# A change to a kernel

A Trainium2 kernel in Tile. Each change is traced through the code before it is run; then its result is given, and at the end why.

## The inputs

From the reference program:

~~~python
D_MODEL = 1024
BATCH = 1
SEQ = 1024
DEPTH = 1
N_HEADS = 8
N_KV_HEADS = 2
HEAD_DIM = 64
ATTN_WIDTH = N_HEADS * HEAD_DIM
KV_WIDTH = N_KV_HEADS * HEAD_DIM
WINDOW = 128
ATTN_BLOCK = 128
CONV_CH = 512
CONV_WIDTH = 31
Q_END = ATTN_WIDTH
K_END = Q_END + KV_WIDTH
V_END = K_END + KV_WIDTH
CONV_END = V_END + 2 * CONV_CH
IN_WIDTH = CONV_END + 2 * D_MODEL
N_EXPERTS = 32
TOP_K = 4
D_EXPERT = D_MODEL
SWIGLU_ALPHA = 1.702
SWIGLU_LIMIT = 7.0
MOE_BLOCK = 128
LN_EPS = 1e-5
DEEPNORM_ALPHA = (2 * DEPTH) ** 0.25
DEEPNORM_BETA = (8 * DEPTH) ** -0.25
kernel_name = "hybrid_swa_sink_conformer_moe_deepnorm"
_drawn_inputs = setup_inputs
def setup_inputs(seed: int = 0) -> dict:
    key = jax.random.key(seed)
    ks = jax.random.split(key, 24)
    def nrm(k, shape, scale):
        return jax.random.normal(k, shape, jnp.float32) * scale
    x = nrm(ks[0], (BATCH, SEQ, D_MODEL), 1.0)
    col_scale = jnp.ones((IN_WIDTH,), jnp.float32).at[K_END:V_END].set(DEEPNORM_BETA)
    w_in = nrm(ks[1], (DEPTH, D_MODEL, IN_WIDTH), D_MODEL ** -0.5) * col_scale
    b_in = nrm(ks[2], (DEPTH, IN_WIDTH), 0.02)
    attn_sinks = nrm(ks[3], (DEPTH, N_HEADS), 0.5)
    w_attn_br = nrm(ks[4], (DEPTH, ATTN_WIDTH, D_MODEL), ATTN_WIDTH ** -0.5 * DEEPNORM_BETA)
    conv_w = nrm(ks[5], (DEPTH, CONV_WIDTH, CONV_CH), CONV_WIDTH ** -0.5)
    conv_b = nrm(ks[6], (DEPTH, CONV_CH), 0.02)
    conv_ln_g = 1.0 + nrm(ks[7], (DEPTH, CONV_CH), 0.02)
    conv_ln_b = nrm(ks[8], (DEPTH, CONV_CH), 0.02)
    w_conv_br = nrm(ks[9], (DEPTH, CONV_CH, D_MODEL), CONV_CH ** -0.5 * DEEPNORM_BETA)
    b_conv_br = nrm(ks[10], (DEPTH, D_MODEL), 0.02)
    w_o = nrm(ks[11], (DEPTH, D_MODEL, D_MODEL), D_MODEL ** -0.5 * DEEPNORM_BETA)
    ln1_g = 1.0 + nrm(ks[12], (DEPTH, D_MODEL), 0.02)
    ln1_b = nrm(ks[13], (DEPTH, D_MODEL), 0.02)
    w_router = nrm(ks[14], (DEPTH, D_MODEL, N_EXPERTS), D_MODEL ** -0.5)
    b_router = nrm(ks[15], (DEPTH, N_EXPERTS), 0.01)
    w_up = nrm(ks[16], (DEPTH, N_EXPERTS, D_MODEL, 2 * D_EXPERT), D_MODEL ** -0.5)
    b_up = nrm(ks[17], (DEPTH, N_EXPERTS, 2 * D_EXPERT), 0.02)
    w_down = nrm(ks[18], (DEPTH, N_EXPERTS, D_EXPERT, D_MODEL), D_EXPERT ** -0.5 * DEEPNORM_BETA)
    b_down = nrm(ks[19], (DEPTH, N_EXPERTS, D_MODEL), 0.02)
    ln2_g = 1.0 + nrm(ks[20], (DEPTH, D_MODEL), 0.02)
    ln2_b = nrm(ks[21], (DEPTH, D_MODEL), 0.02)
    return {"x": x, "w_in": w_in, "b_in": b_in, "attn_sinks": attn_sinks, "w_attn_br": w_attn_br,
            "conv_w": conv_w, "conv_b": conv_b, "conv_ln_g": conv_ln_g, "conv_ln_b": conv_ln_b,
            "w_conv_br": w_conv_br, "b_conv_br": b_conv_br, "w_o": w_o, "ln1_g": ln1_g, "ln1_b": ln1_b,
            "w_router": w_router, "b_router": b_router, "w_up": w_up, "b_up": b_up,
            "w_down": w_down, "b_down": b_down, "ln2_g": ln2_g, "ln2_b": ln2_b}
def setup_inputs(seed=0):
    import zlib
    import numpy as np
    out = dict(_drawn_inputs(seed))
    spreads = {}
    factors = {'b_in': 5.049,
     'attn_sinks': 8.0,
     'conv_b': 5.464,
     'conv_ln_g': 7.29,
     'conv_ln_b': 8.0,
     'b_conv_br': 3.73,
     'b_router': 4.316,
     'b_up': 8.0,
     'b_down': 6.532,
     'ln2_g': 2.951,
     'ln2_b': 2.749}
    for name, (base, spread) in spreads.items():
        noise = np.random.default_rng([zlib.crc32(name.encode()), seed]).standard_normal(out[name].shape)
        drawn = base * np.exp(spread * noise) if base else spread * noise
        out[name] = jnp.asarray(drawn.astype(out[name].dtype))
    for name, factor in factors.items():
        out[name] = (out[name] * factor).astype(out[name].dtype)
    return out
~~~

## The kernel

This version passes the check below. Parts that the changes do not touch are left out, as marked.

~~~python
import math
from contextlib import ExitStack
import concourse.bass as bass
import concourse.tile as tile
from concourse import mybir
from concourse.masks import make_identity
from concourse._compat import with_exitstack
F32 = mybir.dt.float32
F32R = mybir.dt.float32r
BF16 = mybir.dt.bfloat16
I32 = mybir.dt.int32
U32 = mybir.dt.uint32
AF = mybir.ActivationFunctionType
ALU = mybir.AluOpType
AX = mybir.AxisListType
PSUM = bass.MemoryType.PSUM
DRAM = bass.MemoryType.DRAM
P = 128
S = 1024
D = 1024
NB = 8
KC = 8
NE = 32
TOPK = 4
CW = 31
PAD = CW - 1
Q_END, K_END, V_END, C_END = 512, 640, 768, 1792
ALPHA = 2.0 ** 0.25
EPS = 1e-5
NEG = -1e30
LIM = 7.0
SWA = 1.702
SIGC = float(1.0 / (1.0 + math.exp(-SWA * LIM)))
NPX = 64
NRAW = 6
NSPL = 5
CAPS = [320, 288, 256, 256, 256, 256, 192, 192, 192, 160, 160, 160, 160, 128, 128, 128,
        128, 128, 128, 128, 128, 128, 96, 96, 96, 64, 64, 64, 64, 64, 64, 64]
ORDER = [v for i in range(16) for v in (i, 31 - i)]
@with_exitstack
def kernel_body(ctx: ExitStack, tc: tile.TileContext, x, w_in, b_in, attn_sinks, w_attn_br,
                              conv_w, conv_b, conv_ln_g, conv_ln_b, w_conv_br, b_conv_br, w_o, ln1_g,
                              ln1_b, w_router, b_router, w_up, b_up, w_down, b_down, ln2_g, ln2_b, out,
                              dbg=None):
    nc = tc.nc
    x, w_in, b_in = x[0], w_in[0], b_in
    w_attn_br, w_conv_br, w_o = w_attn_br[0], w_conv_br[0], w_o[0]
    conv_w, w_router = conv_w[0], w_router[0]
    w_up, b_up, w_down, b_down = w_up[0], b_up[0], w_down[0], b_down[0]
    out = out[0]
    const = ctx.enter_context(tc.tile_pool(name="const", bufs=1))
    dram = ctx.enter_context(tc.tile_pool(name="dram", bufs=1, space=DRAM))
    ident = const.tile([P, P], F32, name="ident")
    make_identity(nc, ident)
    eps_t = const.tile([P, 1], F32, name="eps_t")
    nc.vector.memset(eps_t, EPS)
    hd = dram.tile([S, D], F32, name="hd")
    yd = dram.tile([S + P, D], F32, name="yd")
    xti = dram.tile([P, 2], I32, name="xti")
    xtf = dram.tile([P, 1], F32, name="xtf")
    def split(hi, lo, src):
        nc.scalar.activation(hi, src, AF.Copy)
        nc.vector.tensor_tensor(lo, src, hi.bitcast(F32), op=ALU.subtract)
    def mm3(o, ah, al, bh, bl, start, stop):
        nc.tensor.matmul(o, ah, bh, start=start, stop=False)
        nc.tensor.matmul(o, ah, bl, start=False, stop=False)
        nc.tensor.matmul(o, al, bh, start=False, stop=stop)
    with ExitStack() as dctx:
        dn = dctx.enter_context(tc.tile_pool(name="dn", bufs=1))
        wctx = ExitStack()
        wp = wctx.enter_context(tc.tile_pool(name="wp", bufs=2))
        ps = dctx.enter_context(tc.tile_pool(name="ps", bufs=1, space=PSUM))
        def slot(tag, name, dt=F32, shape=(P, S)):
            return dn.tile(list(shape), dt, name=name, tag=tag)
        def mmps(name):
            return ps.tile([P, 512], F32, name=name, tag="mm", bufs=3)
        xin = []
        for b in range(NB):
            t = slot(f"O{b}", f"xin{b}")
            nc.sync.dma_start(t, x[b * P:(b + 1) * P, :])
            xin.append(t)
            if b == 3:
# ... lines 83 to 89 left out
                srow = const.tile([1, 8], F32, name="srow")
                nc.scalar.dma_start(srow, attn_sinks)
        pcol = const.tile([P, 50], F32, name="pcol")
# ... lines 93 to 96 left out
        cw = const.tile([P, 4, CW], F32, name="cw")
# ... lines 98 to 101 left out
        sinks = const.tile([P, 8], F32, name="sinks")
        nc.gpsimd.partition_broadcast(sinks, srow)
        XH = [slot(f"X{k}", f"xh{k}", F32R) for k in range(KC)]
        XL = [slot(f"X{8 + k}", f"xl{k}", F32R) for k in range(KC)]
# ... lines 106 to 111 left out
        def tmp(name, shape=(P, S)):
            return wp.tile(list(shape), F32, name=name, tag="tmp", bufs=4)
        def load_w(name, *cols):
            raw = wp.tile([P, KC, P], F32, name="wraw" + name, tag="wraw")
            n = P // len(cols)
            for i, c0 in enumerate(cols):
                nc.sync.dma_start(raw[:, :, i * n:(i + 1) * n], w_in[:, c0:c0 + n].rearrange("(k p) n -> p k n", p=P))
            return split_w(raw, name)
        def split_w(raw, name):
            wh = wp.tile([P, KC, P], F32R, name="wh" + name, tag="wh")
            wl = wp.tile([P, KC, P], F32R, name="wl" + name, tag="wl")
            split(wh, wl, raw)
            return wh, wl
        def proj(name, *cols):
            wh, wl = load_w(name, *cols)
            o = []
            for h in range(2):
                t = mmps(f"{name}_{h}")
                for k in range(KC):
                    sl = slice(h * 512, (h + 1) * 512)
                    mm3(t, wh[:, k, :], wl[:, k, :], XH[k][:, sl], XL[k][:, sl], k == 0, k == KC - 1)
                o.append(t)
            return o
        A = []
        for c in range(4):
            a = slot(f"A{c}", f"a{c}", shape=(P, PAD + S))
            nc.gpsimd.memset(a[:, :PAD], 0.0)
            A.append(a)
        for c in range(4):
            sg = tmp(f"sg{c}")
            o = proj(f"ug{c}", V_END + 512 + c * P)
            for h in range(2):
# ... lines 144 to 148 left out
        Q = [slot(f"Q{c}", f"q{c}") for c in range(4)]
        KZ = [slot(f"Q{4 + g}", f"kz{g}") for g in range(2)]
        V = tmp("v")
        VT = slot("Q6", "vt", shape=(P, NB, P))
        nc.gpsimd.memset(KZ[0][64:128, :], 0.0)
        nc.gpsimd.memset(KZ[1][0:64, :], 0.0)
        bq = const.tile([P, 4], F32, name="bq")
# ... lines 156 to 158 left out
        swap = const.tile([P, P], F32, name="swapm")
# ... lines 160 to 176 left out
        for h in range(2):
            t = mmps(f"vT{h}")
            for i in range(4):
                nc.tensor.transpose(t[:, i * P:(i + 1) * P], V[:, (4 * h + i) * P:(4 * h + i + 1) * P], ident)
            nc.scalar.activation(VT[:, 4 * h:4 * h + 4, :], t.rearrange("p (b d) -> p b d", b=4), AF.Copy)
        mask = const.tile([P, 2 * P], F32, name="mask")
        nc.gpsimd.memset(mask, 0.0)
# ... lines 184 to 187 left out
        PT = slot("Q7", "pT", shape=(P, 2, 512))
        OH = [slot(f"O{c}", f"oh{c}", F32R) for c in range(4)]
        OL = [slot(f"O{4 + c}", f"ol{c}", F32R) for c in range(4)]
        for b in range(NB):
            nk = 1 if b == 0 else 2
            W = nk * P
# ... lines 194 to 196 left out
            for c in range(4):
                t = ps.tile([P, 2, 256], F32, name=f"s{b}{c}", tag="s", bufs=2)
# ... lines 199 to 202 left out
            mx = wp.tile([P, 8], F32, name=f"mx{b}", tag="mx")
            nm = wp.tile([P, 8], F32, name=f"nm{b}", tag="nm")
            es = wp.tile([P, 8], F32, name=f"es{b}", tag="es")
            dsum = wp.tile([P, 8], F32, name=f"dsum{b}", tag="dsum")
# ... lines 207 to 222 left out
            ot = ps.tile([P, 512], F32, name=f"o{b}", tag="o", bufs=1)
            for kc in range(nk):
                for g in range(2):
                    pt = ps.tile([P, 512], F32, name=f"pt{b}{kc}{g}", tag="pt", bufs=2)
# ... lines 227 to 235 left out
        C = [slot(f"C{c}", f"c{c}") for c in range(4)]
# ... lines 237 to 240 left out
        onesm = const.tile([P, P], F32, name="onesm")
        nc.vector.memset(onesm, 1.0 / 512.0)
        ZH = [slot(f"A{c}", f"zh{c}", F32R) for c in range(4)]
        ZL = []
# ... lines 245 to 271 left out
        M = [slot(f"Q{c}", f"m{c}") for c in range(KC)]
        for br in range(2):
            YH, YL = (OH, OL) if br == 0 else (ZH, ZL)
            for c in range(KC):
                cs = slice(c * P, (c + 1) * P)
                gt = tmp(f"gt{br}{c}")
                o = proj(f"gt{br}{c}", C_END + br * D + c * P)
                for h in range(2):
                    nc.scalar.activation(gt[:, h * 512:(h + 1) * 512], o[h], AF.Sigmoid, bias=bin_c(14 + br * 8 + c))
                raw = wp.tile([P, 4, P], F32, name=f"rbr{br}{c}", tag="wraw")
                if br == 0:
                    for g in range(2):
                        nc.sync.dma_start(raw[g * 64:(g + 1) * 64],
                                          w_attn_br[g * 256:(g + 1) * 256, cs].rearrange("(c p) n -> p c n", p=64))
                else:
                    nc.sync.dma_start(raw, w_conv_br[:, cs].rearrange("(c p) n -> p c n", p=P))
                wh = wp.tile([P, 4, P], F32R, name=f"whb{br}{c}", tag="wh")
                wl = wp.tile([P, 4, P], F32R, name=f"wlb{br}{c}", tag="wl")
                split(wh, wl, raw)
                for h in range(2):
                    sl = slice(h * 512, (h + 1) * 512)
# ... lines 293 to 302 left out
        wp = dctx.enter_context(tc.tile_pool(name="wp2", bufs=2, reuse_waits="tile"))
        rt = ctx.enter_context(tc.tile_pool(name="rt", bufs=1, side="right", reuse_waits="tile"))
        prt = rt.tile([P, 1], F32, name="prt")
        nc.gpsimd.iota(prt, pattern=[[0, 1]], base=0, channel_multiplier=1, allow_small_or_imprecise_dtypes=True)
        iota1 = rt.tile([P, 320], F32, name="iota1")
        nc.gpsimd.iota(iota1, pattern=[[1, 320]], base=1, channel_multiplier=0, allow_small_or_imprecise_dtypes=True)
        iota0 = rt.tile([P, NE], F32, name="iota0")
        nc.gpsimd.iota(iota0, pattern=[[1, NE]], base=0, channel_multiplier=0, allow_small_or_imprecise_dtypes=True)
        rev = rt.tile([64, NE], F32, name="rev")
        nc.gpsimd.iota(rev, pattern=[[-1, NE]], base=NE - 1, channel_multiplier=0, allow_small_or_imprecise_dtypes=True)
        ecol = rt.tile([64, 1], F32, name="ecol")
        nc.gpsimd.iota(ecol, pattern=[[0, 1]], base=0, channel_multiplier=1, allow_small_or_imprecise_dtypes=True)
        nc.gpsimd.tensor_scalar(ecol[32:64], ecol[32:64], -32.0, None, op0=ALU.add)
        trash = rt.tile([P, 2], F32, name="trash")
        nc.gpsimd.tensor_scalar(trash[:, 0:1], prt, float(S), None, op0=ALU.add)
        nc.gpsimd.tensor_scalar(trash[:, 1:2], prt, -1.0, -float(S), op0=ALU.mult, op1=ALU.add)
        g32 = rt.tile([P, 1], F32, name="g32")
        g64 = rt.tile([P, 1], F32, name="g64")
# ... lines 321 to 323 left out
        before = rt.tile([P, P], BF16, name="before")
        nc.gpsimd.memset(before, 1.0)
        nc.gpsimd.affine_select(before, before, pattern=[[1, P]], compare_op=ALU.is_gt, fill=0.0, base=0,
                                channel_multiplier=-1)
        onesb = rt.tile([P, P], BF16, name="onesb")
        nc.gpsimd.memset(onesb, 1.0)
        AUX = rt.tile([P, NB, NE, 8], BF16, name="AUX")
        nc.gpsimd.tensor_copy(AUX[:, :, :, 0], prt[:, :, None].to_broadcast([P, NB, NE]))
        for b in range(NB):
            nc.gpsimd.memset(AUX[:, b, :, 1], float(b * P))
        nc.gpsimd.memset(AUX[:, :, :, 2], 1.0)
        RMP = rt.tile([P, NB, NE], F32, name="RMP")
        ids = rt.tile([1, NE], I32, name="ids")
        nxi = rt.tile([1, 1], I32, name="nxi")
        capr = rt.tile([P, NE], F32, name="capr")
# ... lines 339 to 341 left out
        LG = []
        for i, ap in enumerate((ln1_g, ln1_b)):
            row = slot(f"C{i}", f"lrow{i}", shape=(1, D))
            nc.sync.dma_start(row, ap)
            bc = slot(f"A{i}", f"lbc{i}")
            nc.gpsimd.partition_broadcast(bc, row)
            LG.append(bc)
        WH, WL = [], []
        for k in range(KC):
            raw = wp.tile([P, D], F32, name=f"wo{k}", tag="wraw")
            nc.sync.dma_start(raw, w_o[k * P:(k + 1) * P, :])
            wh, wl = slot(f"X{k}", f"woh{k}", F32R), slot(f"X{8 + k}", f"wol{k}", F32R)
            split(wh, wl, raw)
            WH.append(wh)
            WL.append(wl)
# ... lines 357 to 359 left out
        brow = wp.tile([1, NE], F32, name="brow0", tag="brow0", bufs=1)
# ... lines 361 to 365 left out
        MSK = slot("A3", "MSK", BF16, (P, NB, NE))
        CM = wp.tile([P, NB + 1, NE], BF16, name="CM", tag="CM", bufs=1)
        RGT = slot("C3", "RGT", shape=(64, NB, P))
        for b in range(NB):
            hb = slot(f"O{b % 2}", f"hb{b}")
            nc.sync.dma_start(hb, x[b * P:(b + 1) * P, :])
            mh = wp.tile([P, KC, P], F32R, name=f"mh{b}", tag="wh")
            ml = wp.tile([P, KC, P], F32R, name=f"ml{b}", tag="wl")
            for k in range(KC):
                split(mh[:, k, :], ml[:, k, :], M[k][:, b * P:(b + 1) * P])
            st = wp.tile([P, 2, 6], F32, name=f"st{b}", tag="st")
            for h in range(2):
# ... lines 378 to 381 left out
                nc.vector.scalar_tensor_tensor(hb[:, sl], hb[:, sl], ALPHA, t, op0=ALU.mult, op1=ALU.add)
                nc.vector.bn_stats(st[:, h, :], hb[:, sl])
            mv = wp.tile([P, 2], F32, name=f"mv{b}", tag="mv")
            nc.vector.bn_aggr(mv, st)
            rstd = wp.tile([P, 1], F32, name=f"rstd{b}", tag="rstd")
            nc.scalar.activation(rstd, mv[:, 1:2], AF.Sqrt, bias=eps_t)
            nc.vector.reciprocal(rstd, rstd)
            nc.vector.scalar_tensor_tensor(hb, hb, mv[:, 0:1], LG[0], op0=ALU.subtract, op1=ALU.mult)
# ... lines 390 to 394 left out
            for i in range(2):
                t = ps.tile([P, 512], F32, name=f"hTp{b}{i}", tag="s", bufs=2)
# ... lines 397 to 399 left out
            t = ps.tile([P, 512], F32, name=f"lgp{b}", tag="o", bufs=1)
            for k in range(KC):
                nc.tensor.matmul(t[:, :P], hT[:, k, :], wr[:, k, :], start=k == 0, stop=k == KC - 1)
            sm = lambda n, sh, dt=F32: wp.tile([P, *sh], dt, name=f"{n}{b}", tag=n)
# ... lines 404 to 426 left out
            t = ps.tile([P, 512], F32, name=f"rkp{b}", tag="o", bufs=1)
# ... lines 428 to 431 left out
            t = ps.tile([P, 512], F32, name=f"rgp{b}", tag="o", bufs=1)
# ... lines 433 to 435 left out
            for h in range(2):
                sl = slice(h * 512, (h + 1) * 512)
                t = ps.tile([P, 512], F32, name=f"ybd{b}{h}", tag="pt", bufs=2)
# ... lines 439 to 441 left out
        small = lambda n, sh, dt=F32: wp.tile(list(sh), dt, name=n, tag=n, bufs=1)
        cm2 = small("cm2", [P, 2, NE], BF16)
        nc.vector.tensor_copy(cm2, CM[:, NB, None, :].to_broadcast([P, 2, NE]))
        t = ps.tile([P, 512], F32, name="cnt_ps", tag="o", bufs=1)
# ... lines 446 to 452 left out
        nc.vector.scalar_tensor_tensor(kcol, ccol, float(NE), rcol, op0=ALU.mult, op1=ALU.add)
# ... lines 454 to 461 left out
        t = ps.tile([P, 512], F32, name="ids_ps", tag="o", bufs=1)
        nc.tensor.matmul(t[0:1, 0:NE], ecol[0:NE], o2[0:NE, 0:NE], start=True, stop=True)
        nc.vector.tensor_copy(ids, t[0:1, 0:NE])
        gp = small("gp", [P, NB, NE])
        for i in range(2):
            t = ps.tile([P, 4, 64], F32, name=f"perm{i}", tag="pt", bufs=2)
# ... lines 468 to 471 left out
        for i in range(3):
            nc.vector.tensor_copy(AUX[:, :, :, 3 + i], gp)
            if i < 2:
                nc.vector.tensor_tensor(gp, gp, AUX[:, :, :, 3 + i], op=ALU.subtract)
        t = ps.tile([P, 512], F32, name="scnt_ps", tag="o", bufs=1)
        bcol = small("bcol", [NE, 2, P])
# ... lines 478 to 483 left out
        nc.vector.tensor_copy(idr, t[:, NE:2 * NE])
        nx, cum, cum2 = small("nx", [P, NE]), small("cum", [P, NE]), small("cum2", [P, NE])
        nc.vector.tensor_scalar(nx, over, 0.0, None, op0=ALU.is_gt)
        for m in range(1, S // P):
            nc.vector.scalar_tensor_tensor(nx, over, float(m * P), nx, op0=ALU.is_gt, op1=ALU.add)
        nc.vector.tensor_copy(cum, nx)
        for d in (1, 2, 4, 8, 16):
            nc.vector.tensor_copy(cum2[:, :d], cum[:, :d])
# ... lines 492 to 496 left out
        nc.vector.tensor_reduce(xcol[:, 1:2], cum2, axis=AX.X, op=ALU.add)
        nc.vector.tensor_tensor(cum, cum, nx, op=ALU.subtract)
        nc.vector.scalar_tensor_tensor(cum, cum, -float(P), capr, op0=ALU.mult, op1=ALU.add)
        nc.vector.tensor_scalar(nx, iota0, xcol[:, 1:2], None, op0=ALU.is_equal)
        nc.vector.tensor_tensor(idr, idr, nx, op=ALU.mult)
        nc.vector.tensor_reduce(xcol[:, 0:1], idr, axis=AX.X, op=ALU.add)
        nc.vector.tensor_tensor(cum, cum, nx, op=ALU.mult)
        nc.vector.tensor_reduce(xcol[:, 2:3], cum, axis=AX.X, op=ALU.add)
        nc.vector.tensor_scalar(xcol[:, 1:2], xcol[:, 1:2], float(NE - 1), None, op0=ALU.min)
        nc.vector.scalar_tensor_tensor(xcol[:, 2:3], prt, float(P), xcol[:, 2:3], op0=ALU.mult, op1=ALU.add)
        xci = small("xci", [P, 2], I32)
        nc.vector.tensor_copy(xci, xcol[:, 0:2])
        nc.sync.dma_start(xti[:, :], xci)
        nc.sync.dma_start(xtf[:, :], xcol[:, 2:3])
    mo = ctx.enter_context(tc.tile_pool(name="mo", bufs=2))
    ps = ctx.enter_context(tc.tile_pool(name="mps", bufs=2, space=PSUM))
    def acc(name):
        return ps.tile([P, 512], F32, name=name, tag="acc", bufs=6)
    def trp(name):
        return ps.tile([P, 512], F32, name=name, tag="tr", bufs=2)
    def mt_(name, shape, dt=F32, bufs=2, tag=None):
        return mo.tile(list(shape), dt, name=name, tag=tag or name.split(":")[0], bufs=bufs)
    class Expert:
        def __init__(self, pfx, cap, rm_of, aux_of, ev, fast=True):
            self.pfx, self.cap, self.rm_of, self.aux_of, self.ev = pfx, cap, rm_of, aux_of, ev
            full, rest = divmod(cap, P)
            self.blocks = [(P, i * P) for i in range(full)]
            c = full * P
            for w in (64, 32):
                if rest & w:
                    self.blocks.append((w, c))
                    c += w
            self.nb = len(self.blocks)
            self.fast = fast
            self.split = fast and full > 0
            self.raw, self.hi, self.lo, self.bias = {}, {}, {}, {}
            self.xg, self.x = {}, {}
            self.act = {}
            self.aT = {}
            self.ys = {}
        def t(self, tag, name, shape, dt=F32, bufs=2):
            return mo.tile(list(shape), dt, name=f"{self.pfx}{name}", tag=tag, bufs=bufs)
        def onehot(self):
            self.oh = oh = self.t("oh", "oh", [P, NB, 3 * P], BF16, 1)
            nfull = self.cap // P * P
            for b in range(NB):
                if nfull:
                    nc.vector.tensor_scalar(oh[:, b, :nfull], iota1[:, :nfull], self.rm_of(b), None, op0=ALU.is_equal)
                for i, (w, c) in enumerate(self.blocks):
                    if w < P:
                        nc.vector.tensor_scalar(oh[:, b, i * P:(i + 1) * P].rearrange("p (r w) -> p r w", w=w),
                                                iota1[:, None, c:c + w].to_broadcast([P, P // w, w]), self.rm_of(b),
                                                None, op0=ALU.is_equal)
        def indices(self):
            nb = self.nb
            t = trp(self.pfx + "auxp")
            for i in range(nb):
                for b in range(NB):
                    nc.tensor.matmul(t[:, i * 8:i * 8 + 6], self.oh[:, b, i * P:(i + 1) * P], self.aux_of(b),
                                     start=b == 0, stop=b == NB - 1)
            m = self.t("mt", "mt", [P, 4, 8], bufs=3)
            nc.vector.tensor_copy(m[:, :nb, 0:6], t[:, :nb * 8].rearrange("p (n c) -> p n c", c=8)[:, :, 0:6])
            self.gate = self.t("gate", "gate", [P, 4], bufs=3)
            tf, sf = self.t("tf", "tf", [P, 4]), self.t("sf", "sf", [P, 4])
            self.gi, self.si = self.t("gi", "gi", [P, 4], I32, 3), self.t("si", "si", [P, 4], I32, 3)
            nc.vector.tensor_tensor(tf[:, :nb], m[:, :nb, 0], m[:, :nb, 1], op=ALU.add)
            nc.vector.tensor_copy(self.gi[:, :nb], tf[:, :nb])
            nc.vector.tensor_reduce(self.gate[:, :nb], m[:, :nb, 3:6], axis=AX.X, op=ALU.add)
            nc.vector.tensor_scalar(sf[:, :nb], m[:, :nb, 2], trash[:, 1:2], trash[:, 0:1], op0=ALU.mult, op1=ALU.add)
            nc.vector.tensor_tensor(sf[:, :nb], sf[:, :nb], tf[:, :nb], op=ALU.add)
            for i, (w, c) in enumerate(self.blocks):
                if w == P:
                    nc.vector.tensor_copy(self.si[:, i:i + 1], sf[:, i:i + 1])
                else:
                    nc.vector.tensor_scalar(self.si[:, i:i + 1], sf[:, i:i + 1], float(P // w),
                                            (g32 if w == 32 else g64), op0=ALU.mult, op1=ALU.add)
        def gather(self, i):
            w = self.blocks[i][0]
            xg = self.xg[i] = self.t("xg", f"xg{i}", [P, D], bufs=2)
            nc.gpsimd.indirect_dma_start(out=xg[:w, :], out_offset=None, in_=hd[:, :],
                                         in_offset=bass.IndirectOffsetOnAxis(ap=self.gi[:w, i:i + 1], axis=0))
        def x_T(self, i):
            w = self.blocks[i][0]
            if w == P and self.fast:
                self.x[i] = (self.t("xh", f"xh{i}", [P, KC, P], F32R, 3), self.t("xl", f"xl{i}", [P, KC, P], F32R, 3))
            else:
                self.x[i] = (self.t("xh" if w == P else f"xr{w}", f"xr{i}", [P, KC, w], bufs=3 if w == P else 2),)
            n = 4 if w == P else 8
            for k0 in range(0, KC, n):
                t = trp(f"{self.pfx}xt{i}{k0}")
                for k in range(n):
                    nc.tensor.transpose(t[:, k * w:(k + 1) * w], self.xg[i][:w, (k0 + k) * P:(k0 + k + 1) * P],
                                        ident[:w, :w])
                tv = t[:, :n * w].rearrange("p (k t) -> p k t", k=n)
                if len(self.x[i]) == 2:
                    split(self.x[i][0][:, k0:k0 + n, :], self.x[i][1][:, k0:k0 + n, :], tv)
                else:
                    nc.scalar.activation(self.x[i][0][:, k0:k0 + n, :], tv, AF.Copy)
        def load(self, s):
            ev = self.ev()
            if s < 8:
                u, kh = divmod(s, 2)
                raw = self.t("raw", f"w{s}", [P, 4, 512], bufs=NRAW)
                nc.sync.dma_start(raw, w_up[bass.ds(ev, 1), kh * 512:(kh + 1) * 512, u * 512:(u + 1) * 512]
                                  .rearrange("e (k p) n -> p (e k) n", p=P))
            else:
                pr, jp = divmod(s - 8, 2)
                raw = self.t("raw", f"w{s}", [P, 2, D], bufs=NRAW)
                nc.sync.dma_start(raw, w_down[bass.ds(ev, 1), pr * 512:(pr + 1) * 512, :]
                                  .rearrange("e (p j) n -> p (e j) n", j=4)[:, 2 * jp:2 * jp + 2, :])
            self.raw[s] = raw
        def split_w(self, s):
            if self.split:
                n = 2 if s < 8 else 1
                self.hi[s], self.lo[s] = [], []
                for h in range(2):
                    src = self.raw[s][:, h * n:(h + 1) * n, :]
                    shape = [P, n, 512 * (2 // n)]
                    hi = self.t("whi", f"h{s}{h}", shape, F32R, NSPL)
                    lo = self.t("wlo", f"l{s}{h}", shape, F32R, NSPL)
                    split(hi, lo, src)
                    self.hi[s] += [hi[:, i, :] for i in range(n)]
                    self.lo[s] += [lo[:, i, :] for i in range(n)]
        def load_bias(self, u):
            row = self.brow = self.t("brow", f"br{u}", [1, 512], bufs=2)
            nc.sync.dma_start(row, b_up[bass.ds(self.ev(), 1), u * 512:(u + 1) * 512])
        def bias_of(self, u):
            row = self.brow
            nc.gpsimd.tensor_scalar(row[:, 1::2], row[:, 1::2], 1.0, None, op0=ALU.add)
            bc = self.t("bc", f"bc{u}", [P, 512])
            nc.gpsimd.partition_broadcast(bc, row)
            for i, (w, c) in enumerate(self.blocks):
                if w == P:
                    self.bias[u, i] = bc
                else:
                    ng = P // w
                    bg = self.bias[u, i] = self.t(f"bg{w}", f"bg{u}{i}", [P, 4 * w])
                    bv = bc.rearrange("p (f g t) -> p f g t", g=ng, t=8 // ng)
                    for g in range(ng):
                        nc.gpsimd.tensor_copy(bg[g * w:(g + 1) * w, :].rearrange("p (f t) -> p f t", f=64),
                                              bv[g * w:(g + 1) * w, :, g, :])
        def mm(self, s):
            if s < 8:
                u, kh = divmod(s, 2)
                if kh == 0:
                    self.acc = [acc(f"{self.pfx}u{u}_{i}") for i in range(self.nb)]
            elif s == 8:
                self.dacc = [[acc(f"{self.pfx}d{i}{h}") for h in range(2 if w == P else 1)]
                             for i, (w, c) in enumerate(self.blocks)]
            raw, hi, lo = self.raw.pop(s), self.hi.pop(s, None), self.lo.pop(s, None)
            for kk in range(4 if s < 8 else 2):
                k = 4 * kh + kk if s < 8 else 2 * (s - 8) + kk
                st, sp = k == 0, k == KC - 1
                for i, (w, c) in enumerate(self.blocks):
                    lhs = self.x[i] if s < 8 else self.aT[i]
                    if w == P:
                        for h in range(1 if s < 8 else 2):
                            o = self.acc[i] if s < 8 else self.dacc[i][h]
                            sl = slice(h * 512, (h + 1) * 512)
                            if self.fast:
                                mm3(o, lhs[0][:, k, :], lhs[1][:, k, :], hi[kk][:, sl], lo[kk][:, sl], st, sp)
                            else:
                                nc.tensor.matmul(o, lhs[0][:, k, :], raw[:, kk, sl], start=st, stop=sp)
                    else:
                        ng = P // w
                        for g in range(ng):
                            if s < 8:
                                o = self.acc[i][g * w:(g + 1) * w, :4 * w]
                                rhs = raw[:, kk, :].rearrange("p (f g t) -> p f g t", g=ng, t=8 // ng)[:, :, g, :]
                            else:
                                n = D // ng
                                o = self.dacc[i][0][g * w:(g + 1) * w, :n]
                                rhs = raw[:, kk, g * n:(g + 1) * n]
                            nc.tensor.matmul(o, lhs[0][:, k, :], rhs, start=st, stop=sp)
        def swiglu(self, u, i):
            w = self.blocks[i][0]
# ... lines 673 to 679 left out
            ln = self.t("ln", f"ln{u}{i}", [P, n // 2])
            nc.vector.tensor_scalar(ln, tt[:, 1::2], 1.0 - LIM, 1.0 + LIM, op0=ALU.max, op1=ALU.min)
            nc.vector.scalar_tensor_tensor(ln, tt[:, 0::2], LIM, ln, op0=ALU.min, op1=ALU.mult)
            nc.vector.scalar_tensor_tensor(self.act[u // 2, i][:, u % 2, :], sg, SIGC, ln, op0=ALU.min, op1=ALU.mult)
        def act_T(self, pr, i):
            w = self.blocks[i][0]
            if pr == 0:
                if w == P and self.fast:
                    self.aT[i] = (self.t("ah", f"ah{i}", [P, KC, P], F32R), self.t("al", f"al{i}", [P, KC, P], F32R))
                else:
                    self.aT[i] = (self.t("ah" if w == P else f"ar{w}", f"ar{i}", [P, KC, w], bufs=2 if w == P else 1),)
            ng = P // w
            nj = 4 // ng
            av = self.act[pr, i].rearrange("p u (f j) -> p j (u f)", j=nj)
            t = trp(f"{self.pfx}aT{i}{pr}")
            for j in range(nj):
                nc.tensor.transpose(t[:, j * P:(j + 1) * P], av[:, j, :], ident)
            if len(self.aT[i]) == 2:
                split(self.aT[i][0][:, 4 * pr:4 * pr + 4, :], self.aT[i][1][:, 4 * pr:4 * pr + 4, :],
                      t.rearrange("p (j t) -> p j t", j=4))
            else:
                tv = t[:, :nj * P].rearrange("p (j g t) -> p g j t", j=nj, g=ng)
                dst = self.aT[i][0][:, 4 * pr:4 * pr + 4, :].rearrange("p (g j) t -> p g j t", g=ng)
                for g in range(ng):
                    nc.scalar.activation(dst[:, g], tv[:, g], AF.Copy)
        def scale_out(self, i):
            w = self.blocks[i][0]
            n = D * w // P
            ys = self.ys[i] = self.t(f"ys{w}", f"ys{i}", [P, n], bufs=2 if w == P else 1)
            for h, a in enumerate(self.dacc[i]):
                m = min(n, 512)
                nc.scalar.activation(ys[:, h * m:(h + 1) * m], a[:, :m], AF.Copy, scale=self.gate[:, i:i + 1])
        def scatter(self, i):
            w = self.blocks[i][0]
            nc.gpsimd.indirect_dma_start(out=yd.rearrange("t (c d) -> (t c) d", c=P // w),
                                         out_offset=bass.IndirectOffsetOnAxis(ap=self.si[:, i:i + 1], axis=0),
                                         in_=self.ys.pop(i), in_offset=None, compute_op=ALU.add)
    with tc.manual_schedule():
        zt = mo.tile([P, D], F32, name="zt", tag="ys128", bufs=2)
        nc.gpsimd.memset(zt, 0.0)
        nc.sync.dma_start(yd[S:S + P, :], zt)
        def expert_of(j):
            ev = []
            def value():
                if not ev:
                    ev.append(nc.sync.value_load(ids[0:1, j:j + 1], min_val=0, max_val=NE - 1))
                return ev[0]
            return Expert(f"p{j}", CAPS[j], lambda b: RMP[:, b, j:j + 1], lambda b: AUX[:, b, j, 0:6], value)
        ex = [expert_of(j) for j in ORDER]
        NS = 12
        total = NS * NE
        def load_step(g):
            n, s = divmod(g, NS)
            ex[n].load(s)
            if s < 8 and s % 2 == 0:
                pass
        for g in range(NRAW):
            load_step(g)
        ex[0].onehot()
        ex[0].indices()
        for i in range(ex[0].nb):
            ex[0].gather(i)
            ex[0].x_T(i)
        ex[0].load_bias(0)
        ex[0].bias_of(0)
        for g in range(2):
            ex[g // NS].split_w(g % NS)
        pending = []
        for g in range(total):
            n, s = divmod(g, NS)
            e, nx = ex[n], ex[n + 1] if n + 1 < NE else None
            if g + 2 < total:
                ex[(g + 2) // NS].split_w((g + 2) % NS)
            e.mm(s)
            if g + NRAW < total:
                load_step(g + NRAW)
            if s in (0, 2, 4):
                e.load_bias(s // 2 + 1)
                e.bias_of(s // 2 + 1)
            elif s == 10 and nx:
                nx.load_bias(0)
                nx.bias_of(0)
            if s < 8 and s % 2:
                for i in range(e.nb):
                    e.swiglu(s // 2, i)
            if 4 <= s < 4 + e.nb:
                e.act_T(0, s - 4)
            if s == 8:
                for i in range(min(2, e.nb)):
                    e.act_T(1, i)
            if s == 9 and e.nb > 2:
                e.act_T(1, 2)
            if nx:
                if s == 0:
                    nx.onehot()
                if s == 1:
                    nx.indices()
                    for i in range(min(2, nx.nb)):
                        nx.gather(i)
                if s == 7:
                    nx.x_T(0)
                    if nx.nb > 2:
                        nx.gather(2)
                if s == 9 and nx.nb > 1:
                    nx.x_T(1)
                if s == 10 and nx.nb > 2:
                    nx.x_T(2)
            if s == 11:
                for i in range(e.nb):
                    e.scale_out(i)
                    pending.append((e, i))
            if pending and s in (3, 5, 6):
                pe, i = pending.pop(0)
                pe.scatter(i)
        for pe, i in pending:
            pe.scatter(i)
    nxv = nc.values_load(nxi[0:1, 0:1], min_val=0, max_val=NPX)
    with tc.For_i(0, nxv, 1) as it:
        xe = mo.tile([1, 2], I32, name="xe", tag="xe")
        nc.sync.dma_start(xe, xti[bass.ds(it, 1), :])
        xb = mo.tile([P, 1], F32, name="xb", tag="xb")
        nc.sync.dma_start(xb, xtf[bass.ds(it, 1), :].to_broadcast([P, 1]))
        ev = nc.sync.value_load(xe[0:1, 0:1], min_val=0, max_val=NE - 1)
        pv = nc.vector.value_load(xe[0:1, 1:2], min_val=0, max_val=NE - 1)
        rmx = mo.tile([P, NB], F32, name="rmx", tag="rmx")
        nc.vector.tensor_copy(rmx[:, :, None], RMP[:, :, bass.ds(pv, 1)])
        auxx = mo.tile([P, NB, 8], BF16, name="auxx", tag="auxx")
        nc.vector.tensor_copy(auxx[:, :, None, 0:6], AUX[:, :, bass.ds(pv, 1), 0:6])
        nc.vector.tensor_scalar(rmx, rmx, xb, None, op0=ALU.subtract)
        e = Expert("x", P, lambda b: rmx[:, b:b + 1], lambda b: auxx[:, b, 0:6], lambda: ev, fast=False)
        e.onehot()
        e.indices()
        e.gather(0)
        e.x_T(0)
        for s in range(12):
            e.load(s)
            if s < 8 and s % 2 == 0:
                e.load_bias(s // 2)
                e.bias_of(s // 2)
            e.mm(s)
            if s < 8 and s % 2:
                e.swiglu(s // 2, 0)
            if s in (3, 7):
                e.act_T(s // 4, 0)
        e.scale_out(0)
        e.scatter(0)
    LG2 = []
    for i, ap in enumerate((ln2_g, ln2_b)):
        row = mo.tile([1, D], F32, name=f"l2row{i}", tag="xg", bufs=2)
        nc.sync.dma_start(row, ap)
        bc = mo.tile([P, D], F32, name=f"l2bc{i}", tag="xh", bufs=3)
        nc.gpsimd.partition_broadcast(bc, row)
        LG2.append(bc)
    for b in range(NB):
        y = mo.tile([P, D], F32, name=f"fy{b}", tag="raw", bufs=6)
        nc.sync.dma_start(y, yd[b * P:(b + 1) * P, :])
        st = mo.tile([P, 2, 6], F32, name=f"fst{b}", tag="fst")
        for h in range(2):
            nc.vector.bn_stats(st[:, h, :], y[:, h * 512:(h + 1) * 512])
        mv = mo.tile([P, 2], F32, name=f"fmv{b}", tag="fmv")
        nc.vector.bn_aggr(mv, st)
        rstd = mo.tile([P, 1], F32, name=f"frs{b}", tag="frs")
        nc.scalar.activation(rstd, mv[:, 1:2], AF.Sqrt, bias=eps_t)
        nc.vector.reciprocal(rstd, rstd)
        nc.vector.scalar_tensor_tensor(y, y, mv[:, 0:1], LG2[0], op0=ALU.subtract, op1=ALU.mult)
        nc.vector.scalar_tensor_tensor(y, y, rstd, LG2[1], op0=ALU.mult, op1=ALU.add)
        nc.sync.dma_start(out[b * P:(b + 1) * P, :], y)
_INS = ['x', 'w_in', 'b_in', 'attn_sinks', 'w_attn_br', 'conv_w', 'conv_b', 'conv_ln_g', 'conv_ln_b', 'w_conv_br',
        'b_conv_br', 'w_o', 'ln1_g', 'ln1_b', 'w_router', 'b_router', 'w_up', 'b_up', 'w_down', 'b_down', 'ln2_g',
        'ln2_b']
_OUTS = [((1, S, D), 'float32')]
def kernel(**inputs):
# ... lines 852 to 858 left out
    for name in _INS:
        a = _np.ascontiguousarray(inputs[name])
        arrays[f"in_{name}_dram"] = a
        args.append(nc.dram_tensor(f"in_{name}_dram", a.shape, _mybir.dt.from_np(a.dtype), kind="ExternalInput").ap())
    for i, (shape, dtype) in enumerate(_OUTS):
        dt = _mybir.dt.from_np(_np.dtype(dtype))
        args.append(nc.dram_tensor(f"out_{i}_dram", shape, dt, kind="ExternalOutput").ap())
# ... lines 866 to 870 left out
~~~

## The check

Each version is built for the chip and then run in the instruction-level simulator with its race detector on. The run must end, and the outputs must be finite and agree with the reference within bounds. A version can fail by a data race, a semaphore race, a deadlock, NaN or inf, wrong values, a read of memory that it has not written, or a refusal by the build. The simulator fills memory that was never written with NaN and refuses most reads of bytes that still belong to an earlier tile. Tile gives a tile its slot at its first write; tiles of one tag take their slots in the order in which the code first writes them, while other ready work may be reordered; a deadlock over slots is found when the kernel is built.

## Change 1, to the kernel above

~~~diff
--- before.py
+++ after.py
@@ -56,6 +56,7 @@
     nc.vector.memset(eps_t, EPS)
     hd = dram.tile([S, D], F32, name="hd")
     yd = dram.tile([S + P, D], F32, name="yd")
+    bud = dram.tile([NE, 2 * D], F32, name="bud")
     xti = dram.tile([P, 2], I32, name="xti")
     xtf = dram.tile([P, 1], F32, name="xtf")
     def split(hi, lo, src):
@@ -132,6 +133,11 @@
                     mm3(t, wh[:, k, :], wl[:, k, :], XH[k][:, sl], XL[k][:, sl], k == 0, k == KC - 1)
                 o.append(t)
             return o
+        for i in range(2):
+            bu = tmp(f"bu{i}", (NE, S))
+            nc.scalar.dma_start(bu, b_up[:, i * S:(i + 1) * S])
+            nc.gpsimd.tensor_scalar(bu[:, 1::2], bu[:, 1::2], 1.0, None, op0=ALU.add)
+            nc.scalar.dma_start(bud[:, i * S:(i + 1) * S], bu)
         A = []
         for c in range(4):
             a = slot(f"A{c}", f"a{c}", shape=(P, PAD + S))
@@ -327,7 +333,7 @@
                                 channel_multiplier=-1)
         onesb = rt.tile([P, P], BF16, name="onesb")
         nc.gpsimd.memset(onesb, 1.0)
-        AUX = rt.tile([P, NB, NE, 8], BF16, name="AUX")
+        AUX = rt.tile([P, NB, NE, 6], BF16, name="AUX")
         nc.gpsimd.tensor_copy(AUX[:, :, :, 0], prt[:, :, None].to_broadcast([P, NB, NE]))
         for b in range(NB):
             nc.gpsimd.memset(AUX[:, b, :, 1], float(b * P))
@@ -508,7 +514,8 @@
         nc.vector.tensor_copy(xci, xcol[:, 0:2])
         nc.sync.dma_start(xti[:, :], xci)
         nc.sync.dma_start(xtf[:, :], xcol[:, 2:3])
-    mo = ctx.enter_context(tc.tile_pool(name="mo", bufs=2))
+    mctx = ExitStack()
+    mo = mctx.enter_context(tc.tile_pool(name="mo", bufs=2))
     ps = ctx.enter_context(tc.tile_pool(name="mps", bufs=2, space=PSUM))
     def acc(name):
         return ps.tile([P, 512], F32, name=name, tag="acc", bufs=6)
@@ -556,9 +563,9 @@
                                      start=b == 0, stop=b == NB - 1)
             m = self.t("mt", "mt", [P, 4, 8], bufs=3)
             nc.vector.tensor_copy(m[:, :nb, 0:6], t[:, :nb * 8].rearrange("p (n c) -> p n c", c=8)[:, :, 0:6])
-            self.gate = self.t("gate", "gate", [P, 4], bufs=3)
+            self.gate = self.t("gate", "gate", [P, 4], bufs=4)
             tf, sf = self.t("tf", "tf", [P, 4]), self.t("sf", "sf", [P, 4])
-            self.gi, self.si = self.t("gi", "gi", [P, 4], I32, 3), self.t("si", "si", [P, 4], I32, 3)
+            self.gi, self.si = self.t("gi", "gi", [P, 4], I32, 4), self.t("si", "si", [P, 4], I32, 5)
             nc.vector.tensor_tensor(tf[:, :nb], m[:, :nb, 0], m[:, :nb, 1], op=ALU.add)
             nc.vector.tensor_copy(self.gi[:, :nb], tf[:, :nb])
             nc.vector.tensor_reduce(self.gate[:, :nb], m[:, :nb, 3:6], axis=AX.X, op=ALU.add)
@@ -572,7 +579,7 @@
                                             (g32 if w == 32 else g64), op0=ALU.mult, op1=ALU.add)
         def gather(self, i):
             w = self.blocks[i][0]
-            xg = self.xg[i] = self.t("xg", f"xg{i}", [P, D], bufs=2)
+            xg = self.xg[i] = self.t("xg", f"xg{i}", [P, D], bufs=3)
             nc.gpsimd.indirect_dma_start(out=xg[:w, :], out_offset=None, in_=hd[:, :],
                                          in_offset=bass.IndirectOffsetOnAxis(ap=self.gi[:w, i:i + 1], axis=0))
         def x_T(self, i):
@@ -619,11 +626,10 @@
                     self.lo[s] += [lo[:, i, :] for i in range(n)]
         def load_bias(self, u):
             row = self.brow = self.t("brow", f"br{u}", [1, 512], bufs=2)
-            nc.sync.dma_start(row, b_up[bass.ds(self.ev(), 1), u * 512:(u + 1) * 512])
+            nc.sync.dma_start(row, bud[bass.ds(self.ev(), 1), u * 512:(u + 1) * 512])
         def bias_of(self, u):
             row = self.brow
-            nc.gpsimd.tensor_scalar(row[:, 1::2], row[:, 1::2], 1.0, None, op0=ALU.add)
-            bc = self.t("bc", f"bc{u}", [P, 512])
+            bc = self.t("bc", f"bc{u}", [P, 512], bufs=3)
             nc.gpsimd.partition_broadcast(bc, row)
             for i, (w, c) in enumerate(self.blocks):
                 if w == P:
@@ -633,8 +639,8 @@
                     bg = self.bias[u, i] = self.t(f"bg{w}", f"bg{u}{i}", [P, 4 * w])
                     bv = bc.rearrange("p (f g t) -> p f g t", g=ng, t=8 // ng)
                     for g in range(ng):
-                        nc.gpsimd.tensor_copy(bg[g * w:(g + 1) * w, :].rearrange("p (f t) -> p f t", f=64),
-                                              bv[g * w:(g + 1) * w, :, g, :])
+                        nc.scalar.activation(bg[g * w:(g + 1) * w, :].rearrange("p (f t) -> p f t", f=64),
+                                             bv[g * w:(g + 1) * w, :, g, :], AF.Copy)
         def mm(self, s):
             if s < 8:
                 u, kh = divmod(s, 2)
@@ -735,8 +741,9 @@
                 pass
         for g in range(NRAW):
             load_step(g)
-        ex[0].onehot()
-        ex[0].indices()
+        for e in ex[:2]:
+            e.onehot()
+            e.indices()
         for i in range(ex[0].nb):
             ex[0].gather(i)
             ex[0].x_T(i)
@@ -771,24 +778,20 @@
                 e.act_T(1, 2)
             if nx:
                 if s == 0:
-                    nx.onehot()
-                if s == 1:
-                    nx.indices()
-                    for i in range(min(2, nx.nb)):
+                    for i in range(nx.nb):
                         nx.gather(i)
-                if s == 7:
-                    nx.x_T(0)
-                    if nx.nb > 2:
-                        nx.gather(2)
-                if s == 9 and nx.nb > 1:
-                    nx.x_T(1)
-                if s == 10 and nx.nb > 2:
-                    nx.x_T(2)
+                if 8 <= s < 8 + nx.nb:
+                    nx.x_T(s - 8)
+                if n + 2 < NE:
+                    if s == 4:
+                        ex[n + 2].onehot()
+                    if s == 6:
+                        ex[n + 2].indices()
             if s == 11:
                 for i in range(e.nb):
                     e.scale_out(i)
                     pending.append((e, i))
-            if pending and s in (3, 5, 6):
+            if pending and s in (1, 5, 9):
                 pe, i = pending.pop(0)
                 pe.scatter(i)
         for pe, i in pending:
@@ -803,7 +806,7 @@
         pv = nc.vector.value_load(xe[0:1, 1:2], min_val=0, max_val=NE - 1)
         rmx = mo.tile([P, NB], F32, name="rmx", tag="rmx")
         nc.vector.tensor_copy(rmx[:, :, None], RMP[:, :, bass.ds(pv, 1)])
-        auxx = mo.tile([P, NB, 8], BF16, name="auxx", tag="auxx")
+        auxx = mo.tile([P, NB, 6], BF16, name="auxx", tag="auxx")
         nc.vector.tensor_copy(auxx[:, :, None, 0:6], AUX[:, :, bass.ds(pv, 1), 0:6])
         nc.vector.tensor_scalar(rmx, rmx, xb, None, op0=ALU.subtract)
         e = Expert("x", P, lambda b: rmx[:, b:b + 1], lambda b: auxx[:, b, 0:6], lambda: ev, fast=False)
@@ -823,22 +826,24 @@
                 e.act_T(s // 4, 0)
         e.scale_out(0)
         e.scatter(0)
+    mctx.close()
+    fin = ctx.enter_context(tc.tile_pool(name="fin", bufs=2, reuse_waits="tile"))
     LG2 = []
     for i, ap in enumerate((ln2_g, ln2_b)):
-        row = mo.tile([1, D], F32, name=f"l2row{i}", tag="xg", bufs=2)
+        row = fin.tile([1, D], F32, name=f"l2row{i}", tag=f"l2row{i}", bufs=1)
         nc.sync.dma_start(row, ap)
-        bc = mo.tile([P, D], F32, name=f"l2bc{i}", tag="xh", bufs=3)
+        bc = fin.tile([P, D], F32, name=f"l2bc{i}", tag=f"l2bc{i}", bufs=1)
         nc.gpsimd.partition_broadcast(bc, row)
         LG2.append(bc)
     for b in range(NB):
-        y = mo.tile([P, D], F32, name=f"fy{b}", tag="raw", bufs=6)
+        y = fin.tile([P, D], F32, name=f"fy{b}", tag="fy", bufs=8)
         nc.sync.dma_start(y, yd[b * P:(b + 1) * P, :])
-        st = mo.tile([P, 2, 6], F32, name=f"fst{b}", tag="fst")
+        st = fin.tile([P, 2, 6], F32, name=f"fst{b}", tag="fst")
         for h in range(2):
             nc.vector.bn_stats(st[:, h, :], y[:, h * 512:(h + 1) * 512])
-        mv = mo.tile([P, 2], F32, name=f"fmv{b}", tag="fmv")
+        mv = fin.tile([P, 2], F32, name=f"fmv{b}", tag="fmv")
         nc.vector.bn_aggr(mv, st)
-        rstd = mo.tile([P, 1], F32, name=f"frs{b}", tag="frs")
+        rstd = fin.tile([P, 1], F32, name=f"frs{b}", tag="frs")
         nc.scalar.activation(rstd, mv[:, 1:2], AF.Sqrt, bias=eps_t)
         nc.vector.reciprocal(rstd, rstd)
         nc.vector.scalar_tensor_tensor(y, y, mv[:, 0:1], LG2[0], op0=ALU.subtract, op1=ALU.mult)
~~~

### Trace

1. The hunks, in order.
- `bud` is a new DRAM tile [32, 2048].
- `bu0` and `bu1` (tag `tmp`, [32, 1024]) receive `b_up` halves, get +1 on odd columns, and go to `bud`.
- `AUX` loses two entries in its last dim, 8 to 6.
- `mo` moves to `mctx`.
- Rings: `gate` and `gi` 3 to 4, `si` 3 to 5, `xg` 2 to 3, `bc` 2 to 3.
- `load_bias` reads `bud`, and `bias_of` loses the +1. The `bg` copies go from GpSimd to ScalarE.
- The prologue makes one-hots and indices for experts 0 and 1. In the loop, gathers are at s=0, `x_T` at s=8.., `onehot`/`indices` of n+2 at s=4/6, scatters at s in (1, 5, 9).
- `auxx` shrinks. After the runtime loop `mctx.close()`, and the final layer norm uses pool `fin`.

2. Are all the bytes of `bud` written before a read? With i=0 columns 0:1024, with i=1 columns 1024:2048, on all 32 rows. `b_up` is [32, 2048] after `b_up[0]`. Readers take `u * 512` for u=0..3, the last ending at 2048. The write goes through the tile `bud` and the read `bud[bass.ds(self.ev(), 1), ...]` through the same tile, so the dependency is recorded. The Trainium skill's DMA page says that two DMAs are not ordered by engine and need the completion semaphore. Tile emits that wait from the recorded dependency on `bud`, so the question closes on the shared tile name.

3. Is +1 applied exactly once, and to the right columns? `bu[:, 1::2]` with i=1 starts at global column 1025, odd, because S=1024 is even. Inside a 512 row, odd local columns are odd global ones. The old line in `bias_of` is gone. Both users, the static experts and the loop's `e.load_bias(s // 2)`, read `bud`. Values equal the old fp32 sums.

4. `tmp` has 4 slots of [P, 1024]. The two `bu` tiles are taken first and each is released by its own store to `bud`. The next `tmp` is `sg0`. Nothing held by `bu` depends on a later tile, so no slot cycle arises.

5. `AUX` with six entries: used indices are 0 (`prt`), 1 (`float(b * P)`), 2 (1.0), and 3, 4, 5 (`3 + i`). The matmul operand is `AUX[:, b, j, 0:6]`. Its start is (b*32+j)*12 bytes, a multiple of 2, as bf16 needs. `auxx[:, :, None, 0:6]` is [128, 8, 1, 6], the same shape as its source. No printed line touches 6 or 7.

6. ScalarE copies in `bias_of`. For w=64: ng=2, t=4, the destination is [64, 64, 4], 256 values = 4*64. For w=32: ng=4, t=2, [32, 64, 2], 128 = 4*32. Input and output begin at the same partition, 0/32/64/96, and both are SBUF fp32. ScalarE may read and write there. Each group writes its own partitions, so the whole `bg` is written.

7. Can these copies block the ScalarE queue in manual order? The copy for u+1 at step s waits for the broadcast, which waits for the `brow` load and a `bc` slot. With 3 slots, at s=0 u=1 is taken while u=0 lives until `swiglu(0)` at s=1; at s=2 the third tile comes, with u=0 already consumed. Every awaited reader stands earlier in the code. `bg64` with 2 slots: u=0 and u=1 are live together, and u=2 is taken at s=2 after the swiglu at s=1. No cycle.

8. Index rings. During expert n at s=6, `indices` of n+2 takes slots. `gate` live: n, n+1, n+2, that is 3 of 4, since n-1 was scaled at its s=11. `gi`: n+1 was gathered at s=0 of n, so two or so are live. `si`: n-1 may have a scatter pending until s=9, so n-1, n, n+1, n+2 make 4 of 5. First trip: the prologue fills experts 0 and 1, and at n=0 s=6 expert 2. Last: n=29 makes 31, guarded by `n + 2 < NE`. `oh` has one slot: expert 0 one-hot, indices, then expert 1; later s=4 fills and s=6 reads, before the next s=4.

9. Gather before its indices? At n, s=0 gathers `nx`=n+1, whose `indices` ran at s=6 of n-1, or in the prologue for 1. Blocks number at most 3 (320 is 128+128+64; 288 is 128+128+32). `xg` with 3 slots holds all three from s=0. `x_T` at s=8, 9, 10 frees them, before the next s=0. In the prologue each gather is followed by its transpose. For nb=1 or 2, `8 <= s < 8 + nx.nb` covers every block.

10. `xh` with 3 slots: at s=8, `mm(8)` no longer reads `e.x`, and the up steps ended with `mm(7)`. At most two full blocks of `nx` are added. `mm(0)` of `nx` comes after s=10. PSUM tag `tr` has 2 slots and each tile is drained by the code right after its matmuls: at s=8 two `act_T` then one `x_T`, and at s=6 a possible `act_T` then `indices`. This holds.

11. Scatters at 1, 5, 9: three pops cover up to three blocks queued at s=11. `pending` is empty by s=9, before the next `scale_out` asks for `ys128` (2 slots), `ys64` or `ys32` (1 each). At s=11 the append precedes the pop test, but 11 is not in (1, 5, 9). After the last expert the tail loop flushes. Successive accumulates into `yd` need completion waits by the DMA page; all go through tile `yd`, so they are recorded as overlapping writes.

12. `mctx.close()`: `mo` is the latest pool on the left of SBUF, `rt` is on the right, and `mps` is in PSUM. `fin` then covers the bytes of `mo` with `reuse_waits="tile"`. The last `mo` users are the loop's scatter and copies, which it must wait for. `fin` needs 8*4096 + 4*4096 bytes plus small tiles, about 48 KiB. Each `fy`, `l2row` and `l2bc` is written before it is read, and no `mo` tile is named after the close.

13. Space. Growth in `mo`: `xg` 4096, `bc` 2048, four extra small slots about 128. Shrinkage: `AUX` 4096 to 3072 on the right side, and `fst`, `fmv`, `frs` leave `mo`. Net about 5 KiB. The printed tags: `raw` 49152, `whi`+`wlo` 40960, `xh`+`xl` 24576, `xg` 12288, `ah`+`al` 16384, `ys` 11264, `xr` 6144, `oh` 6144, `bc` 6144, `brow` 4096, `bg` 3072, `ar` 3072, `ln` 2048, about 181 KiB. The tiles `tt`, `sg` and `act` of `swiglu` are in omitted lines, so the total against 208 KiB cannot be formed. With `rt` and `const` near 10 KiB there is room for roughly 17 KiB of them, which is plausible but narrow.

14. Weighing. No ring cycle, unwritten read, double bias or unordered access was found. The riskiest new access is the read of `bud`, closed by both halves being stored through the same DRAM tile. The remaining doubt is SBUF space, which would be a refusal by the build. The forecast is a pass.

Verdict before the run: it passes the check (chance of passing: 80 in 100).

### Result

The version passed the check.

## Why change 1 passed

A near version deadlocked:

~~~text
DeadlockException: Deadlock detected!
Tile p31ys0_6161 (needed by I-6162, InstActivation from kernel.py::717) is waiting for a slot of tag 'ys64' of pool 'mo' (bufs=1); all of that tag's slots are held by p0ys2_5858.
Tile p1w8_6357 (needed by I-6358, InstDMACopy from kernel.py::612) is waiting for a slot of tag 'raw' of pool 'mo' (bufs=6); all of that tag's slots are held by p1w2_6068, p1w3_6095, p1w4_6125, p1w5_6159, p1w6_6214, p1w7_6277.
If the tiles on a line above must be live at the same time, raise bufs= for their tag or give some of them another tag.
  line 871, in kernel: with _tile.TileContext(nc) as tc:
~~~

From that version to this one:

~~~diff
--- before.py
+++ after.py
@@ -792,5 +792,5 @@
                     e.scale_out(i)
                     pending.append((e, i))
-            if pending and s in (2, 7):
+            if pending and s in (1, 5, 9):
                 pe, i = pending.pop(0)
                 pe.scatter(i)
~~~

The place most easily broken is the number of scatters per expert against the single `ys64` slot. `ex[0]` is p0 with cap 320: blocks 128, 128 and 64, so `scale_out` at s=11 queues three entries in `pending`. `ex[1]` is p31 with cap 64, whose only output also needs `ys64`, and `scale_out` asks `bufs=2 if w == P else 1`.

The near version popped at `s in (2, 7)`, two per expert. p0's blocks 0 and 1 went out and p0ys2 stayed queued. Its scatter would be written only at s=2 of the next expert, p1, after p31's `scale_out` at s=11. Under `tc.manual_schedule()` ScalarE then waits at p31ys0 for a slot that a later scatter must free, which is the first line of the message. The second line belongs to the same cycle: the splits of p1w2 onward stand behind that wait on ScalarE, so p1w2 to p1w7 keep all six `raw` slots.

With `s in (1, 5, 9)` there are three pops, no expert has more than three blocks, and `pending` is empty before every s=11. The rule, that under a manual order, when all of a tag's slots are held, their releasing instructions must not all stand, on their own engines or through the work they wait for, behind the instruction that needs the next tile of that tag, comes from the code's order and the message.

On a chip. No chip run of this version is shown, and a pass in the simulator leaves that open.

The trace in hindsight. The forecast was right. Step 11 decided it: three pops cover "up to three blocks queued at s=11" and `pending` is empty before the next request for `ys128`, `ys64` or `ys32`. That is exactly what the near version lacked. Step 14 named the `bud` read as the riskiest access rather than this ring. Step 13 rested on left-out lines of `swiglu` and estimated `rt` and `const`; step 12 rested on an assumed placement of `fin`. The pass settles that the build found space and that no slot cycle remained.

To carry over. When deferred scatters are moved to other steps of a manually scheduled loop, count the pops per expert against the largest number of blocks queued, and check that the queue empties before the next write to a tag with one slot.
